# A change to a kernel

A Trainium2 kernel in raw Bass. Each change is traced through the code before it is run; then its result is given, and at the end why.

## The inputs

From the reference program:

~~~python
D_MODEL = 1024
BATCH = 1
SEQ = 512
DEPTH = 2
DEC_BATCH = 8
DEC_SEQ = 4
PAST_LEN = 4096
PAGE_SIZE = 128
HEAD_DIM = 64
N_HEADS = D_MODEL // HEAD_DIM
N_KV_HEADS_A = 4
WINDOW_A = 128
DILATED_GROUPS = ((128, 1), (512, 4), (2048, 16))
N_GROUPS_B = len(DILATED_GROUPS)
BLOCK = 128
NUM_BUCKETS = 32
MAX_DISTANCE = 2048
D_FF = ((8 * D_MODEL // 3 + 127) // 128) * 128
ALPHA = (2 * DEPTH) ** 0.25
BETA = (8 * DEPTH) ** -0.25
LN_EPS = 1e-5
NEG_INF = -1e30
N_LAYERS_A = (DEPTH + 1) // 2
N_LAYERS_B = DEPTH // 2
QKV_A = (N_HEADS + 2 * N_KV_HEADS_A) * HEAD_DIM
QKV_B = N_GROUPS_B * 3 * N_HEADS * HEAD_DIM
SCALE = HEAD_DIM ** -0.5
kernel_name = "hybrid_swa_sink_dilated_macaron_deepnorm_step"
_drawn_inputs = setup_inputs
def setup_inputs(seed: int = 0) -> dict:
    key = jax.random.key(seed)
    ks = jax.random.split(key, 20)
    f32 = jnp.float32
    nrm = lambda k, shape, scale: jax.random.normal(k, shape, f32) * scale
    lb_a = min(WINDOW_A, PAST_LEN)
    lb_b = [min(w, PAST_LEN) for (w, _) in DILATED_GROUPS]
    return {
        "x_prompt": nrm(ks[0], (BATCH, SEQ, D_MODEL), 1.0),
        "x_sample": nrm(ks[1], (DEC_BATCH, DEC_SEQ, D_MODEL), 1.0),
        "cache_a_kv": nrm(ks[2], (N_LAYERS_A, DEC_BATCH, lb_a, 2, N_KV_HEADS_A, HEAD_DIM), 1.0),
        "cache_b1_kv": nrm(ks[3], (N_LAYERS_B, DEC_BATCH, lb_b[0], 2, N_HEADS, HEAD_DIM), 1.0),
        "cache_b2_kv": nrm(ks[4], (N_LAYERS_B, DEC_BATCH, lb_b[1], 2, N_HEADS, HEAD_DIM), 1.0),
        "cache_b3_kv": nrm(ks[5], (N_LAYERS_B, DEC_BATCH, lb_b[2], 2, N_HEADS, HEAD_DIM), 1.0),
        "rel_bias_table": nrm(ks[6], (NUM_BUCKETS, N_HEADS), 0.3),
        "ln_gain": 1.0 + nrm(ks[7], (DEPTH, 3, D_MODEL), 0.02),
        "ln_bias": nrm(ks[8], (DEPTH, 3, D_MODEL), 0.02),
        "ffn_w_gate": nrm(ks[9], (DEPTH, 2, D_MODEL, D_FF), D_MODEL ** -0.5),
        "ffn_w_up": nrm(ks[10], (DEPTH, 2, D_MODEL, D_FF), D_MODEL ** -0.5),
        "ffn_w_down": nrm(ks[11], (DEPTH, 2, D_FF, D_MODEL), BETA * D_FF ** -0.5),
        "attn_a_w_qkv": nrm(ks[12], (N_LAYERS_A, D_MODEL, QKV_A), D_MODEL ** -0.5),
        "attn_a_w_o": nrm(ks[13], (N_LAYERS_A, N_HEADS * HEAD_DIM, D_MODEL), BETA * (N_HEADS * HEAD_DIM) ** -0.5),
        "attn_a_sinks": nrm(ks[14], (N_LAYERS_A, N_HEADS), 0.5),
        "attn_b_w_qkv": nrm(ks[15], (N_LAYERS_B, D_MODEL, QKV_B), D_MODEL ** -0.5),
        "attn_b_w_o": nrm(ks[16], (N_LAYERS_B, N_HEADS * HEAD_DIM, D_MODEL), BETA * (N_HEADS * HEAD_DIM) ** -0.5),
    }
def setup_inputs(seed=0):
    import zlib
    import numpy as np
    out = dict(_drawn_inputs(seed))
    spreads = {}
    factors = {'rel_bias_table': 2.83, 'attn_a_sinks': 8.0}
    for name, (base, spread) in spreads.items():
        noise = np.random.default_rng([zlib.crc32(name.encode()), seed]).standard_normal(out[name].shape)
        drawn = base * np.exp(spread * noise) if base else spread * noise
        out[name] = __import__('jax').numpy.asarray(drawn.astype(out[name].dtype))
    for name, factor in factors.items():
        out[name] = (out[name] * factor).astype(out[name].dtype)
    return out
~~~

## The kernel

This version passes the check below. Parts that the changes do not touch are left out, as marked.

~~~python
from contextlib import ExitStack
import numpy as np
import concourse.bass as bass
from concourse import mybir
F32 = mybir.dt.float32
F32R = mybir.dt.float32r
ALU = mybir.AluOpType
ACT = mybir.ActivationFunctionType
AX_X = mybir.AxisListType.X
P = 128
D_MODEL = 1024
KC = D_MODEL // P
# ... lines 13 to 16 left out
TOK = SEQ + SAMPLE
HALF = TOK // 2
D_FF = ((8 * D_MODEL // 3 + 127) // 128) * 128
FC = D_FF // P
FU = FC // 2
# ... lines 22 to 82 left out
def build(nc, t, o):
# ... lines 84 to 86 left out
    with ExitStack() as ctx:
# ... lines 88 to 103 left out
        xh = sb("xh", [P, KC, TOK], F32R)
        xl = sb("xl", [P, KC, TOK], F32R)
        raw = [sb(f"raw{i}", [P, FU, P]) for i in range(RAW)]
        wh = [sb(f"wh{i}", [P, FU, P], F32R) for i in range(2)]
        wl = [sb(f"wl{i}", [P, FU, P], F32R) for i in range(2)]
        ident = sb("ident", [P, P])
# ... lines 110 to 189 left out
        bank = [ctx.enter_context(nc.psum_tensor(f"bank{i}", [P, 512], F32)) for i in range(8)]
        raw_in = [sem(f"raw_in{i}") for i in range(RAW)]
        wh_rdy, wl_rdy = sem("wh_rdy"), sem("wl_rdy")
        mm_done = sem("mm_done")
# ... lines 194 to 199 left out
        ln_msq, ln_dev, ln_rs, ln_nrm, ln_xh = (sem("ln_" + n) for n in ("msq", "dev", "rs", "nrm", "xh"))
# ... lines 201 to 259 left out
        def acc(s, h):
            return bank[2 * s + h][:, 0:HALF]
        halves = [slice(0, HALF), slice(HALF, TOK)]
# ... lines 263 to 291 left out
        def skewed(eng, n_pairs, stages):
            last = max(lag for _, lag in stages)
# ... lines 294 to 312 left out
        count = {"kt": [0, 0], "ss": [0, 0], "cp": 0, "v": 0}
        for r in runs:
            r.kt_before, r.ss_before, r.cp_after, r.cp0 = [], [], [], count["cp"]
            for i, (gi, g, kind, p_) in enumerate(r.items):
                b = i % 2
                r.kt_before.append(count["kt"][b])
                r.ss_before.append(count["ss"][b])
                count["ss"][b] += 16
                if kind == "k":
                    count["kt"][b] += 16
                if kind == "v":
                    count["v"] += 16
                else:
                    count["cp"] += 1
                r.cp_after.append(count["cp"])
            r.kt_total, r.ss_total, r.v_total, r.cp_total = list(count["kt"]), list(count["ss"]), count["v"], count["cp"]
# ... lines 329 to 429 left out
        def _(sp):
            sp.dma_start(ident[:], t["c_ident"]).then_inc(cst_ld, 16)
# ... lines 432 to 570 left out
            def load_decode(layer):
                L = LAYER[layer]
                D = L["D"]
                sp.wait_ge(d_zero, 2 * layer + 1)
                for k in range(2):
                    sp.dma_start(D["qn"][k * SAMPLE:(k + 1) * SAMPLE], q_d[layer]).then_inc(d_qn, 16)
                def load_cached(x, which):
                    n, g, taus = x.what
                    slot_free(x)
                    sp.dma_start(D["kv"][x.slot][:], cached(layer, n, g, taus[0], which)).then_inc(d_kv[x.slot], 16)
                for p_ in range(L["end"]):
                    if keys_at(L, p_):
                        load_cached(keys_at(L, p_), 0)
                    for x in L["kn"][2 * p_:2 * p_ + 2]:
                        load_new(layer, x, 0)
                    if values_at(L, p_):
                        load_cached(values_at(L, p_), 1)
                    for i, x in enumerate(L["vn"]):
                        if p_ == new_value_at(L, i):
                            load_new(layer, x, 1)
            peeled = 0
            for ph in phases:
                if ph is qkv[0]:
                    load_qkv_a(ph, range(RAW))
                    load_bias(pass_a)
                    load_qkv_a(ph, range(RAW, ph.units))
                elif ph.kind == "qkv":
                    if not peeled:
                        load_first(ph)
                    load_bias(pass_b[2 * ph.run.rnd + (ph.run.items[0][1] > 0)])
                    n0 = 4 * ph.run.rnd + 2 * (ph.run.items[0][1] > 0)
                    keep_small(1, n0, n0 + 2)
                    keep_small(0, n0, n0 + 2)
                    load_units(ph, 1)
                else:
                    if ph is down[0, 0]:
                        load_norms()
                        repeat_lines()
                    if ph.kind == "down" and ph.l == 0:
                        load_decode_constants(ph.f)
                    load_units(ph, peeled)
                peeled = int(ph.kind == "qkv")
                if peeled:
                    load_first(ph.next)
                if ph is qkv[0]:
                    load_decode(0)
                if ph is qkv[1, 1, 1]:
                    load_decode(1)
            for b in range(NBLK + 1):
                sp.wait_ge(out_ca, b + 1)
                sp.wait_ge(out_cv, b + 1)
                if b < NBLK:
                    sp.dma_start(o["y_prompt"][0, b * P:(b + 1) * P, :], yout[:, b, :]).then_inc(out_done, 16)
                else:
                    sp.dma_start(o["y_sample"].rearrange("n t d -> (n t) d"), yout[0:SAMPLE, NBLK, :]).then_inc(out_done, 16)
            for f in range(2 * DEPTH):
                sp.wait_ge(copy_done[f], 16 * RAW * (UP_ITS + DOWN_ITS))
            sp.wait_ge(copy_done[2 * DEPTH], 16 * 2 * 4)
            sp.wait_ge(new_done, 16 * 4)
            sp.wait_ge(v_out, count["v"])
            for b in range(2):
                sp.wait_ge(kt_out[b], count["kt"][b])
                sp.wait_ge(ss_out[b], count["ss"][b])
            sp.wait_ge(out_done, 16 * (NBLK + 1))
        @block.tensor
        def _(pe):
            def gemm(slot, ks, hi, lo, s, hs, start, stop):
                for k in ks:
                    for h in hs:
                        a = acc(s, h)
                        pe.matmul(a, wl[slot][:, k, :], hi(k)[:, halves[h]], start=start and k == 0, stop=False)
                        pe.matmul(a, wh[slot][:, k, :], lo(k)[:, halves[h]], start=False, stop=False)
                        last = pe.matmul(a, wh[slot][:, k, :], hi(k)[:, halves[h]], start=False, stop=stop and k == ks[-1])
                return last
            def x_hi_(k):
                return xh[:, k, :]
            def x_lo_(k):
                return xl[:, k, :]
            def unit(ph, it, j):
                pe.wait_ge(wl_rdy, it * RAW + (ph.u0 + j + 5))
# ... lines 651 to 666 stand in the diff
            def centre(n):
                for h in range(2):
                    pe.wait_ge(z_add[h], KC * n + 1)
                    mm = pe.matmul(bank[4 + h][:, 0:HALF], ones_c[:], z[:, 0, halves[h]], start=True, stop=True)
                mm.then_inc(c_mm, 1)
            def stats(n, m, hs=(0, 1)):
                for h in hs:
                    if m:
                        pe.wait_ge(z_add[h], KC * n + m + 1)
                    else:
                        pe.wait_ge(z0_rdy, n + 1)
                    pe.matmul(bank[4 + h][:, 0:HALF], ones[:], z[:, m, halves[h]], start=m == 0, stop=m == KC - 1)
                for h in hs:
                    pe.wait_ge(sq_rdy, sq_count(n, m, h))
                    mm = pe.matmul(bank[6 + h][:, 0:HALF], ones[:], sqb[m % 2][:, halves[h]], start=m == 0, stop=m == KC - 1)
                mm.then_inc(st_read, 1)
            def acc_ready(ph, n, m):
                if m < 2:
                    pe.wait_ge(acc_free[m], ph.t0 // 2 + 2)
                else:
                    pe.wait_ge(z_add[1], KC * n + m - 1)
            def project_down(ph, n):
                def part(i, hs, ks=range(FU)):
                    m, u = i // 2, i % 2
                    return gemm(u, ks, lambda k: hh[:, u * FU + k, :], lambda k: hl[:, u * FU + k, :], m % 2, hs, u == 0, u == 1)
                def weights_ready(i):
                    pe.wait_ge(wl_rdy, ph.u0 + i + 5)
                    pe.wait_ge(hl_rdy, FC * ph.ffn + (FC if i % 2 else FU) + 2)
                for i in range(14):
                    weights_ready(i)
                    if i % 2 == 0:
                        acc_ready(ph, n, i // 2)
                    part(i, (0, 1)).then_inc(mm_done, 1)
                    if i == 2:
                        centre(n)
                    if i == 5:
                        stats(n, 0)
                    if i >= 5 and i % 2:
                        stats(n, (i - 3) // 2)
                weights_ready(14)
                acc_ready(ph, n, 7)
                part(14, (0,))
                weights_ready(15)
                part(15, (0,)).then_inc(half_done, 1)
                stats(n, 6)
                part(14, (1,), range(5))
# ... lines 713 to 718 stand in the diff
                    return gemm(i % 2, ks, x_hi_, x_lo_, i % 2, hs, True, ks[-1] == KC - 1)
                for i in range(6):
                    pe.wait_ge(wl_rdy, ph.u0 + i + 5)
                    acc_ready(ph, n, i)
                    if i == 1:
                        part(i, (0, 1), range(4))
                        centre(n)
                        part(i, (0, 1), range(4, KC)).then_inc(mm_done, 1)
                    else:
                        part(i, (0, 1)).then_inc(mm_done, 1)
                    if i >= 4:
                        stats(n, 2 * i - 8)
                        stats(n, 2 * i - 7)
                for i in (6, 7):
                    pe.wait_ge(wl_rdy, ph.u0 + i + 5)
                    acc_ready(ph, n, i)
                    mm = part(i, (0,))
                mm.then_inc(half_done, 1)
                stats(n, 4)
                stats(n, 5)
                part(6, (1,)).then_inc(mm_done, 1)
                stats(n, 6, (0,))
# ... lines 741 to 746 stand in the diff
                    pe.transpose(bank[4 + b][:, c * P:(c + 1) * P], R["st"][b][:, c * P:(c + 1) * P], ident[:])
                pe.transpose(bank[6 + b][0:SAMPLE, 0:P], R["st"][b][:, SEQ:TOK], ident[:]).then_inc(tr_done, 1)
            def qkv_run(ph, n):
                r = ph.run
                def turn(it, j):
                    pe.wait_ge(acc_free[(j - 1) % 2], it * 2 + ((ph.t0 + j - 1) // 2 + 3))
                    pe.wait_ge(tr_free[(j - 1) % 2], it * 2 + ((r.tr0 + j - 1) // 2 + 2))
                    tokens_major(r.R, (j - 1) % 2)
                if ph.paired:
                    first_units(ph, n)
                for j in range(RAW):
                    if j > 1 or not ph.paired:
                        unit(ph, 0, j)
                    if j:
                        turn(0, j)
                with pe.Fori(1, ph.units // RAW) as it:
                    for j in range(RAW):
                        unit(ph, it, j)
                        turn(it, j)
                turn(ph.units // RAW, 0)
            def attention(ps, run):
                R = ps.R
                all_read(run.ph)
                pe.wait_ge(qk_cp, run.cp_total)
                for b in range(2):
                    pe.wait_ge(tr_free[b], (run.tr0 + run.n) // 2 + 2)
                def scores(i, blk):
                    b = blk % 2
                    pe.wait_ge(qs_rdy, i * 4 + (ps.u0 + blk + 1))
                    pe.wait_ge(sm_done, i * 4 + (ps.u0 + blk + 1))
                    for hd in range(2):
                        if ps.dilated:
                            for g in range(2):
                                rhs = R["k"][g][:, bass.ds(i, 1), blk * P:(blk + 1) * P].rearrange("p o n -> p (o n)")
                                c = hd * 256 + g * P
                                mm = pe.matmul(bank[b][:, c:c + P], R["qs"][b][:, 2 * g + hd, :], rhs, start=True, stop=True)
                        else:
                            c0 = first_col(ps, blk)
                            kt_ = i // 4 if ps is pass_a else i
                            rhs = R["k"][0][:, bass.ds(kt_, 1), (blk - 1) * P + c0:(blk + 1) * P].rearrange("p o n -> p (o n)")
                            mm = pe.matmul(bank[b][:, hd * 256 + c0:(hd + 1) * 256], R["qs"][b][:, hd, :], rhs, start=True, stop=True)
                    mm.then_inc(sc_done, 1)
                def turn(i, blk):
                    b = blk % 2
                    pe.wait_ge(ex_done, i * 4 + (ps.u0 + blk + 1))
                    pe.wait_ge(ptc_done, i * 4 + (ps.u0 + blk + 1))
                    for hd in range(2):
                        for kb in range(first_col(ps, blk) // P, 2):
                            c = hd * 256 + kb * P
                            mm = pe.transpose(bank[4 + b][:, c:c + P], R["st"][b][:, c:c + P], ident[:])
                    mm.then_inc(pt_done, 1)
                def values(i, blk):
                    b = blk % 2
                    pe.wait_ge(ptc_done, i * 4 + (ps.u0 + blk + 3))
                    pe.wait_ge(oev_done, i * 4 + (ps.u0 + blk + 1))
                    vt = i // 4 if ps is pass_a else i
                    for hd in range(2):
                        kbs = range(first_col(ps, blk) // P, 2)
                        for kb in kbs:
                            if ps.dilated:
                                src = R["v"][kb][:, blk, bass.ds(vt * P, P)]
                            else:
                                src = R["v"][0][:, blk - 1 + kb, bass.ds(vt * P, P)]
                            c = hd * 256 + kb * P
                            mm = pe.matmul(bank[2 + b][:, hd * P:(hd + 1) * P], R["kt"][b][:, c:c + P], src,
                                           start=kb == kbs[0], stop=kb == kbs[-1])
                    mm.then_inc(pv_done, 1)
                skewed(pe, ps.pairs, [(scores, 0), (turn, 1), (values, 2)])
                end = ps.u0 + ps.units
                pe.wait_ge(sm_done, end + 2)
                pe.wait_ge(ptc_done, end + 2)
                pe.wait_ge(oev_done, end + 2)
            def outputs_a():
                for b in range(NBLK):
                    pe.wait_ge(ow_rdy, b + 1)
                for p_ in range(PAIRS):
                    if p_ >= 2:
                        pe.wait_ge(ot_v, p_ - 1)
                    for b in range(NBLK):
                        mm = pe.transpose(bank[6 + p_ % 2][:, b * P:(b + 1) * P], RA["o"][0][:, b, p_ * P:(p_ + 1) * P], ident[:])
                    mm.then_inc(ot_done, 1)
            def outputs_b(r):
                pe.wait_ge(ow_rdy, NBLK + 8 * (r + 1))
                for p_ in range(4):
                    if p_:
                        pe.wait_ge(ot_v, PAIRS + 4 * r + p_)
                    for y in range(2):
                        for b in range(NBLK):
                            mm = pe.transpose(bank[6 + y][:, b * P:(b + 1) * P], RB["o"][y][:, b, p_ * P:(p_ + 1) * P], ident[:])
                    mm.then_inc(ot_done, 1)
            def decode(layer):
# ... lines 838 to 854 left out
                def scores_by_row(T):
# ... lines 856 to 859 left out
                    for g in range(G):
                        mm = pe.transpose(bank[4][:, g * P:(g + 1) * P], D["s"][:, g, T * P:(T + 1) * P], ident[:])
                    mm.then_inc(d_st, 1)
                def probs_by_key(T):
# ... lines 864 to 867 left out
                    for g in range(G):
                        mm = pe.transpose(bank[5][:, g * P:(g + 1) * P], D["sm"][T % 2][:, g * P:(g + 1) * P], ident[:])
# ... lines 870 to 895 left out
                for p_ in range(PAIRS):
                    src = D["qn"][0:SAMPLE, 0, :] if layer == 0 else D["ot"][0:SAMPLE, :]
                    mm = pe.transpose(bank[4][:, p_ * SAMPLE:(p_ + 1) * SAMPLE], src[:, p_ * P:(p_ + 1) * P], ident[0:SAMPLE, 0:SAMPLE])
# ... lines 899 to 907 left out
            for c in range(KC):
                if c >= 4:
                    pe.wait_ge(ln_aff, c - 3)
                for b in range(NBLK):
                    pe.transpose(bank[c % 4][:, b * P:(b + 1) * P], xin[:, b, c * P:(c + 1) * P], ident[:])
                pe.transpose(bank[4 + c % 4][:, 0:SAMPLE], xsin[:, c * P:(c + 1) * P], ident[0:SAMPLE, 0:SAMPLE]).then_inc(init_t, 1)
# ... lines 914 to 945 left out
            for b in range(NBLK + 1):
# ... lines 947 to 951 left out
                for c in range(KC):
                    mm = pe.transpose(bank[2 * (b % 2) + c // 4][0:w, (c % 4) * P:(c % 4 + 1) * P], z[:, c, b * P:b * P + w], ident[:])
# ... lines 954 to 970 left out
        def stage_tile(eng, copy, r, i):
# ... lines 972 to 980 left out
            else:
                u0, u1 = HALF // 4, (SEQ - HALF) // 4
                v = st[:, 0:SEQ].rearrange("p (c u) -> p c u", c=4)
                copy(v[:, :, 0:u0], acc(s, 0).rearrange("p (u c) -> p c u", c=4))
                copy(v[:, :, u0:u0 + u1], acc(s, 1)[:, 0:SEQ - HALF].rearrange("p (u c) -> p c u", c=4))
                copy(st[:, SEQ:TOK], acc(s, 1)[:, SEQ - HALF:HALF]).then_inc(acc_free[s], 1)
# ... lines 987 to 1003 left out
        def _(act):
            def split(ph, i, j, it):
                act.wait_ge(raw_in[j], it * (16 * ph.dmas) + (ph.land0[j] + 16 * ph.dmas))
                act.wait_ge(mm_done, i + (ph.u0 + 1))
                act.copy(wh[j % 2][:, 0:ph.chunks, :], raw[j][:, 0:ph.chunks, :]).then_inc(wh_rdy, 1)
# ... lines 1009 to 1015 left out
            def centre(n):
                act.wait_ge(c_mm, n + 1)
                act.copy(rstd[:, halves[0]], bank[4][:, 0:HALF])
                act.copy(rstd[:, halves[1]], bank[5][:, 0:HALF]).then_inc(c_rdy, 1)
# ... lines 1020 to 1030 left out
            def mean_square(n, h):
                act.wait_ge(st_read, sq_count(n, KC - 1, h))
                act.activation(sqb[0][:, halves[h]], bank[4 + h][:, 0:HALF], ACT.Square).then_inc(ln_msq, 1)
# ... lines 1034 to 1036 left out
            def affine(n, h, q, last):
                act.wait_ge(ln_nrm, 8 * n + 4 * h + q + 1)
                for c in (2 * q, 2 * q + 1):
                    v = z[:, c, halves[h]]
                    if not last:
                        act.activation(xh[:, c, halves[h]], v, ACT.Identity, bias=shift[:, n, c:c + 1], scale=gain[:, n, c:c + 1])
# ... lines 1043 to 1083 left out
            def high(k, c):
                act.wait_ge(ln_aff, KC * k + c + 1)
                act.copy(xh[:, c, :], z[:, c, :]).then_inc(x_hi, 1)
# ... lines 1087 to 1123 left out
            def outputs_a():
                for p_ in range(PAIRS):
                    act.wait_ge(ot_done, p_ + 1)
                    act.copy(xh[:, p_, 0:SEQ], bank[6 + p_ % 2][:]).then_inc(ot_a, 1)
            def keep_high(r):
                act.wait_ge(ot_v, PAIRS + 4 * (r + 1))
                act.copy(xh[:, 4 * r:4 * r + 4, 0:SEQ], RB["at"][:]).then_inc(sp_h, 1)
# ... lines 1131 to 1141 left out
            def decode(layer):
# ... lines 1143 to 1186 left out
                act.copy(xh[:, :, SEQ:TOK], bank[4][:, 0:KC * SAMPLE].rearrange("p (c s) -> p c s", c=KC)).then_inc(d_ta, 1)
# ... lines 1188 to 1235 left out
        def _(dve):
            steps = {"cmb": 0}
            def split(ph, i, j, it):
                dve.wait_ge(wh_rdy, i + (ph.u0 + 1))
                v = wh[j % 2][:, 0:ph.chunks, :]
# ... lines 1241 to 1263 left out
            def spread(n, h):
                dve.wait_ge(ln_msq, 2 * n + h + 1)
                r = rstd[:, halves[h]]
                dve.scalar_tensor_tensor(r, bank[6 + h][:, 0:HALF], LN_EPS, sqb[0][:, halves[h]], ALU.add, ALU.subtract).then_inc(ln_rs, 1)
                dve.wait_ge(ln_rs, 2 * (2 * n + h) + 1)
                dve.reciprocal(r, r).then_inc(ln_rs, 1)
            def deviate(n, h, q):
                m = bank[4 + h][:, None, 0:HALF].to_broadcast([P, 2, HALF])
                dve.tensor_tensor(pair(h, q), pair(h, q), m, ALU.subtract).then_inc(ln_dev, 1)
            def scale(n, h, q):
# ... lines 1274 to 1276 left out
                r = rstd[:, None, halves[h]].to_broadcast([P, 2, HALF])
                dve.tensor_tensor(pair(h, q), pair(h, q), r, ALU.mult).then_inc(ln_nrm, 1)
            def low(n, h, q):
                dve.wait_ge(ln_xh, 8 * n + 4 * h + q + 1)
                c = slice(2 * q, 2 * q + 2)
                dve.tensor_tensor(xl[:, c, halves[h]], pair(h, q), xh[:, c, halves[h]].bitcast(F32), ALU.subtract).then_inc(x_lo[h], 2)
# ... lines 1283 to 1330 left out
            def low_first(c):
                dve.wait_ge(x_hi, c + 1)
                for h in range(2):
                    dve.tensor_tensor(xl[:, c, halves[h]], z[:, c, halves[h]], xh[:, c, halves[h]].bitcast(F32), ALU.subtract).then_inc(x_lo[h], 1)
# ... lines 1335 to 1394 left out
            def outputs_a():
                for p_ in range(PAIRS):
                    dve.wait_ge(ot_a, p_ + 1)
                    dve.tensor_tensor(xl[:, p_, 0:SEQ], bank[6 + p_ % 2][:], xh[:, p_, 0:SEQ].bitcast(F32), ALU.subtract).then_inc(ot_v, 1)
            def keep_low(r):
                dve.wait_ge(sp_h, r + 1)
                dve.tensor_tensor(xl[:, 4 * r:4 * r + 4, 0:SEQ], RB["at"][:], xh[:, 4 * r:4 * r + 4, 0:SEQ].bitcast(F32), ALU.subtract).then_inc(sp_l, 1)
# ... lines 1402 to 1413 left out
            def decode(layer):
# ... lines 1415 to 1544 left out
                dve.tensor_tensor(xl[:, :, SEQ:TOK], v, xh[:, :, SEQ:TOK].bitcast(F32), ALU.subtract).then_inc(d_tv, 1)
# ... lines 1546 to 1594 left out
        def _(pool):
# ... lines 1596 to 1761 left out
def kernel(**inputs):
# ... lines 1763 to 1776 left out
    return tuple(r.results[0][f"out_{name}"] for name, _ in _OUTS)
~~~

## The check

Each version is built for the chip and then run in the instruction-level simulator with its race detector on. The run must end, and the outputs must be finite and agree with the reference within bounds. A version can fail by a data race, a semaphore race, a deadlock, NaN or inf, wrong values, a read of memory that it has not written, or a refusal by the build. The simulator fills memory that was never written with NaN and refuses most reads of bytes that still belong to an earlier tile.

## Change 1, to the kernel above

~~~diff
--- before.py
+++ after.py
@@ -651,16 +651,23 @@
                 pe.wait_ge(acc_free[j % 2], it * 2 + (ph.t0 // 2 + j // 2 + 2))
                 gemm(j % 2, range(KC), x_hi_, x_lo_, j % 2, (0, 1), True, True).then_inc(mm_done, 1)
             def first_units(ph, n):
+                if n:
+                    keep_busy(0, 12)
                 for j in range(2):
                     pe.wait_ge(wl_rdy, ph.u0 + j + 5)
                     pe.wait_ge(acc_free[j], ph.t0 // 2 + 2)
                 for h in range(2):
+                    if h and n:
+                        keep_busy(6, 20)
                     for k in range(KC):
                         pe.wait_ge(x_lo[h], KC * n + k + 1)
                         for j in range(2):
                             mm = gemm(j, [k], x_hi_, x_lo_, j, (h,), True, k == KC - 1)
                             if h == 1 and k == KC - 1:
                                 mm.then_inc(mm_done, 1)
+            def keep_busy(b, count):
+                for _ in range(count):
+                    pe.matmul(bank[b][:, 0:HALF], wh[0][:, 0, :], xh[:, 0, 0:HALF], start=True, stop=True)
             def all_read(ph):
                 for s in range(2):
                     pe.wait_ge(acc_free[s], (ph.t0 + ph.tiles) // 2 + 2)
@@ -713,6 +720,7 @@
                 stats(n, 7, (0,))
                 part(14, (1,), range(5, FU)).then_inc(mm_done, 1)
                 part(15, (1,)).then_inc(mm_done, 1)
+                keep_busy(0, 10)
                 stats(n, 7, (1,))
             def project_wo(ph, n):
                 def part(i, hs, ks=range(KC)):
@@ -741,6 +749,7 @@
                 stats(n, 7, (0,))
                 part(7, (1,)).then_inc(mm_done, 1)
                 stats(n, 6, (1,))
+                keep_busy(0, 16)
                 stats(n, 7, (1,))
             def tokens_major(R, b):
                 for c in range(NBLK):
~~~

### Trace

1. The hunks, in order.
 - `first_units`: when `n` is nonzero, `keep_busy(0, 12)` runs before any wait. Before the `h == 1` pass, `keep_busy(6, 20)` runs.
 - New `keep_busy(b, count)`: `count` matmuls into `bank[b][:, 0:HALF]`, reading `wh[0][:, 0, :]` and `xh[:, 0, 0:HALF]`. It has no wait and no increment.
 - `project_down`: `keep_busy(0, 10)` after unit 15's `mm_done`, before `stats(n, 7, (1,))`.
 - `project_wo`: `keep_busy(0, 16)` between `stats(n, 6, (1,))` and `stats(n, 7, (1,))`.

2. Legality. SEQ=512 and SAMPLE=32 give TOK=544 and HALF=272. The output is 272 fp32 = 1088 bytes, within one 2 KiB bank. The operands are F32R like those in `gemm`, and `start=True` overwrites. `keep_busy` is defined inside the PE function before `first_units` is called, so the name resolves.

3. Is bank 0 still being read? `acc(0, 0)` is bank 0. In `project_down` its last tile is m=6 (i=12, 13); m=7 uses banks 2 and 3. Before `keep_busy(0, 10)`, `stats(n, 6)` waits `z_add[0] >= KC*n+7`, the count for tile 6 half 0. That drains the bank. In `project_wo` unit 6 is slot 0, and `stats(n, 6, (0,))` supplies the same wait. Nothing else writes bank 0 before `first_units`, so its 12 matmuls find it drained as well. The new `start=True` touches only bank 0's bits, and no group is open there.

4. Is bank 6 free at `keep_busy(6, 20)`? DVE `spread(n, 0)` reads `bank[6]`. The h=0 loop has already waited `x_lo[0]` up to `KC*n+8`, and `low` follows `ln_xh`, `ln_nrm` and the reciprocal of half 0. The read has therefore finished. `spread(n, 1)` uses bank 7. `wl_rdy >= ph.u0+5` has been waited too, so `wh[0]` holds unit 0, whose `mm_done` is not yet given. `xh` half 0 chunk 0 is written, since `x_lo[0]` was waited. This site is ordered.

5. Who else touches `xh[:, 0, 0:HALF]` at the other sites? ACT's `affine(n, 0, 0, ...)` does `act.activation(xh[:, c, halves[h]], ...)` with c=0, h=0, which is exactly those bytes. Its printed wait is `ln_nrm >= 8*n+1`. Going backwards: `scale` on DVE increments `ln_nrm`; `spread(n, 0)` waits `ln_msq >= 2*n+1`; `mean_square(n, 0)` waits `st_read >= sq_count(n, 7, 0)`, and `stats(n, 7, (0,))` supplies that increment. The chain for half 0 thus starts at `stats(n, 7, (0,))`, ahead of `keep_busy(0, 10)`.

6. Does PE order its read before or after that write? After `stats(n, 7, (0,))`, `project_down` runs the rest of 14 and 15, the 10 extra matmuls, `stats(n, 7, (1,))`, then (next phase) 12 more. Waits on that path are `z_add[1]` and `sq_rdy` for m=7, half 1; neither is itself an `affine` result, and whether ACT squares m=7, half 1 after `affine(n, 0, 0)` is left out. The `x_lo` wait, which would order the write first in any case, comes only after the 12. In the other direction, `keep_busy` increments nothing. The later `st_read` for half 1 gates `mean_square(n, 1)`, not the printed half 0 chain. Could the omitted ACT order put `affine(n, 0, 0)` behind `mean_square(n, 1)`? Through `st_read` that could cover the 10, but not the 12 in `first_units`, which follow the last `st_read`.

7. Does `wh[0]` close? In `project_down` unit 14 is slot 0. ACT `split` for the next phase's unit 0 waits `mm_done >= i + (ph.u0 + 1)`, and next u0 is u0+16, so u0+17. With `mm_done` apparently primed by 2 (slot reuse at distance two), unit 14 reaches u0+17. That increment precedes the new matmuls, so `act.copy(wh[0]...)` may run beneath the 10. The PE wait for the result, `wl_rdy`, stands after the 12. ACT's placement of this split is left out, but no placement supplies an increment from the 12.

8. `project_wo` is similar: half 0 chunk 0 of `xh` becomes dead after `part(7, (0,))`, since the remaining parts read only half 1. `stats(n, 7, (0,))` lets `affine(n, 0, 0)` proceed before `keep_busy(0, 16)` reads half 0 again, and slot 0 was released by unit 6's `mm_done`; whether the `sq_rdy` wait of `stats(n, 6, (1,))` orders them is left out with ACT's order.

9. Values: the junk results in banks 0 and 6 are overwritten by later `start=True` matmuls, so finite wrong numbers are unlikely. No wait is added, so no deadlock. The first suspect is `keep_busy(0, 12)`, which reads `xh` chunk 0 half 0 and `wh[0]`, both written by ACT, before its own `x_lo` and `wl_rdy` waits. The forecast is a data race in SBUF.

Verdict before the run: it fails with a data race (chance of passing: 5 in 100).

### Result

The version failed with a data race.

~~~text
RaceCondition: Single-core race (core 0)
READ(sb_wh0) without proper synchronization with prior op WRITE(sb_wh0) which is Activation instruction #144, but this READ is only synchronized with Activation instructions through #141.
Prior Instruction I-14233 : ACT TensorCopy wait:S[mm_done]>=61 out=[dt.float32r@sb_wh0_set:[[1408, 128], [1, 1024]]] in=[dt.float32@sb_raw0_set:[[1408, 128], [1, 1024]]]  update:S[wh_rdy]++1
Current Instruction I-3357 :  PE Matmult out=[dt.float32@bank0_set:[[512, 128], [1, 272]]] in=[dt.float32r@sb_xh_set:[[4352, 128], [1, 272]], dt.float32r@sb_wh0_set:[[1408, 128], [1, 128]]] start_tensor_calc=True stop_tensor_calc=True tile_size=(128, 128) tile_position=(0, 0) 
~~~

## Trying a fix

Step 7 found it: ACT's `wh[0]` write #144 waits only `mm_done>=61`, while PE's filler into bank 0, synchronised through #141, still reads it. `keep_busy` needs operands nobody rewrites, which also cures step 6's `xh` hazard; `ident`, loaded once in the printed lines, serves every call.

~~~diff
--- before.py
+++ after.py
@@ -668,5 +668,5 @@
             def keep_busy(b, count):
                 for _ in range(count):
-                    pe.matmul(bank[b][:, 0:HALF], wh[0][:, 0, :], xh[:, 0, 0:HALF], start=True, stop=True)
+                    pe.matmul(bank[b][:, 0:P], ident[:], ident[:], start=True, stop=True)
             def all_read(ph):
                 for s in range(2):
~~~

All four calls now read only `ident`, which PE already uses in its opening transposes, so neither `wh[0]` nor `xh` can race with the filler. The output shrinks to 128 columns of the same banks, drained as steps 3 and 4 argue. No count or space changes. The remaining risk is a left-out reader of bank 0 or 6, or a left-out write of `ident`; both look unlikely. Chance of passing: 88 in 100.

The patched version passed the check.

The run confirms that constant operands remove the reported race; only the simulator checked this version. The patch cures the fault without adding a wait. It gives up the filler's shape: 128 columns of `ident` instead of 272 of `xh`, read as F32 instead of F32R. The 20 matmuls into bank 6, which step 4 found ordered, changed operands too. That `ident` has no left-out writer was a guess the pass supports.

## Why change 1 failed

The rule, stated in the message, is that a read must be synchronized with the earlier write of its bytes. In the passing kernel every printed matmul reading `wh` belongs to a unit whose later `mm_done` protects it; the filler into bank 0 comes after the release and increments nothing.

On a chip likely only the checker objects: the junk in banks 0 and 6 is overwritten by a later `start=True`, per the PSUM page. Not run.

The trace in hindsight. The forecast was right. Step 7 decided it: unit 14's `mm_done` comes before the added matmuls, and for u0 = 44 (44 gate and up units precede the down phase, inferred from FC = 22 because the phase list is left out) its u0+17 is the message's 61. Step 7's priming by two was a guess, since the priming is left out; 61 is u0+17 whatever the priming, so it does not test the guess, and with a priming of one unit 15 would reach it, still ahead of the 10. Steps 5, 6 and 8 on `xh` rested partly on unseen ACT order; the message reports only `wh[0]`, and the patch replaced both operands at once, so the runs neither show nor rule out the `xh` race. Step 9 ranked the 12 first; whether that phase is paired is left out. The patched version still writes the banks of steps 3 and 4, in fewer columns, which supports those steps in the simulator.

To carry over. When filler matmuls are added to keep the PE busy, check that each operand's slot is still held at that point. A matmul that reads a weight slot and is placed after the `mm_done` that releases that slot races with that refill, even though its result is discarded, unless a wait for the refill comes before it or the refill waits for the matmul's completion.
